# Third-branch gate matmuls interleaved with the attention loop: split into a wide and a narrow accumulation, with a new step pacing and a new Activation schedule

A Trainium2 kernel in raw Bass, reviewed for correctness before it was run.

## The reference

~~~python
import jax, jax.numpy as jnp
from jax import lax
import numpy as np
D_MODEL = 1024
BATCH = 1
SEQ = 512
DEPTH = 1
DEC_BATCH = 8
DEC_SEQ = 16
PAST_LEN = 256
CHUNK = 64
N_MEM = 256
H_A = 8
HD_A = 128
H_KV = 2
H_IDX = 16
D_IDX = 64
TOPK_MAX = 256
Q_BLOCK = 128
H_G = 4
DK_G = 128
DV_G = 256
GATE_RANK = 16
GATE_TEMP = 16.0
H_M = 4
HD_M = 256
N_GROUPS = 4
E_PER_GROUP = 8
N_EXPERTS = N_GROUPS * E_PER_GROUP
D_EXPERT = 256
TOP_E = 2
MOE_BLOCK = 128
N_BRANCH = 3
EPS = 1e-6
NEG_INF = -1e30
SPLITS = (H_A * HD_A, H_KV * HD_A, H_KV * HD_A,
          H_IDX * D_IDX, D_IDX, H_IDX,
          H_G * DK_G, H_G * DK_G, H_G * DV_G,
          GATE_RANK, H_G * DV_G,
          H_M * HD_M,
          N_BRANCH * D_MODEL)
D_IN = sum(SPLITS)
kernel_name = 'hybrid_stream_dsa_gla_hmoe'
def rmsnorm(x, g):
    xf = x.astype(jnp.float32)
    y = xf * lax.rsqrt(jnp.mean(xf * xf, axis=-1, keepdims=True) + EPS)
    return (y * g).astype(x.dtype)
def split_cols(p):
    parts = []
    off = 0
    for n in SPLITS:
        parts.append(p[..., off:off + n])
        off += n
    return parts
def dsa_attend(q, qi, wi, k, v, ki, q_pos, k_pos, top_k):
    B, Tq = q.shape[:2]
    rel = jax.nn.relu(jnp.einsum('bthd,bsd->bths', qi, ki) * D_IDX ** -0.5)
    score = jnp.einsum('bth,bths->bts', wi, rel).astype(jnp.float32)
    adm = (k_pos[None, :] // CHUNK) <= (q_pos[:, None] // CHUNK)
    score = jnp.where(adm[None], score, NEG_INF)
    sel_score, sel_idx = lax.top_k(score, top_k)
    valid = sel_score > NEG_INF * 0.5
    k_sel = jax.vmap(lambda kb, ib: kb[ib])(k, sel_idx)
    v_sel = jax.vmap(lambda vb, ib: vb[ib])(v, sel_idx)
    qg = q.reshape(B, Tq, H_KV, H_A // H_KV, HD_A)
    logits = jnp.einsum('btgrd,btkgd->btgrk', qg, k_sel).astype(jnp.float32) * HD_A ** -0.5
    logits = jnp.where(valid[:, :, None, None, :], logits, NEG_INF)
    prob = jax.nn.softmax(logits, axis=-1).astype(v.dtype)
    o = jnp.einsum('btgrk,btkgd->btgrd', prob, v_sel)
    return o.reshape(B, Tq, H_A * HD_A)
def gla_chunked(q, k, v, log_a, s0, chunk):
    B, T, H, DK = q.shape
    DV = v.shape[-1]
    n = T // chunk
    r = lambda t: t.reshape(B, n, chunk, H, t.shape[-1])
    q, k, v = r(q), r(k), r(v)
    b = jnp.cumsum(r(log_a.astype(jnp.float32)), axis=2)
    b_last = b[:, :, -1:]
    qe = q * jnp.exp(b).astype(q.dtype)
    ke = k * jnp.exp(-b).astype(k.dtype)
    kd = k * jnp.exp(b_last - b).astype(k.dtype)
    causal = jnp.tril(jnp.ones((chunk, chunk), dtype=bool))
    att = jnp.where(causal, jnp.einsum('bnihk,bnjhk->bnhij', qe, ke), 0.0).astype(v.dtype)
    o_intra = jnp.einsum('bnhij,bnjhv->bnihv', att, v)
    decay = jnp.exp(b_last[:, :, 0]).astype(s0.dtype)
    def step(S, xs):
        qe_c, kd_c, v_c, dec_c, oi_c = xs
        o = oi_c + jnp.einsum('bihk,bhkv->bihv', qe_c, S)
        S = S * dec_c[..., None] + jnp.einsum('bjhk,bjhv->bhkv', kd_c, v_c)
        return S, o
    xs = (jnp.moveaxis(qe, 1, 0), jnp.moveaxis(kd, 1, 0), jnp.moveaxis(v, 1, 0),
          jnp.moveaxis(decay, 1, 0), jnp.moveaxis(o_intra, 1, 0))
    s_fin, o = lax.scan(step, s0, xs)
    return jnp.moveaxis(o, 0, 1).reshape(B, T, H, DV), s_fin
def memory_kv(mem, mem_norm_g, w_mem_kv, mem_k_norm_g):
    B, M, _ = mem.shape
    kv = rmsnorm(mem, mem_norm_g) @ w_mem_kv
    mk = rmsnorm(kv[..., :H_M * HD_M].reshape(B, M, H_M, HD_M), mem_k_norm_g)
    mv = kv[..., H_M * HD_M:].reshape(B, M, H_M, HD_M)
    return mk, mv
def mem_attend(q, mk, mv):
    B, T = q.shape[:2]
    logits = jnp.einsum('bthd,bmhd->bhtm', q, mk).astype(jnp.float32) * HD_M ** -0.5
    prob = jax.nn.softmax(logits, axis=-1).astype(mv.dtype)
    return jnp.einsum('bhtm,bmhd->bthd', prob, mv).reshape(B, T, H_M * HD_M)
def hmoe(x, ffn_norm_g, w_group_router, b_group_router, w_expert_router, b_expert_router,
         w_exp_gate, w_exp_up, w_exp_down):
    B, T, D = x.shape
    n = B * T
    blk = MOE_BLOCK if n % MOE_BLOCK == 0 else n
    h = rmsnorm(x, ffn_norm_g).reshape(n // blk, blk, D)
    def mix(hb):
        g_logit = (hb @ w_group_router + b_group_router).astype(jnp.float32)
        g_prob = jax.nn.softmax(g_logit, axis=-1)
        g_idx = jnp.argmax(g_logit, axis=-1)
        g_w = jnp.take_along_axis(g_prob, g_idx[:, None], axis=-1)
        e_logit = (hb @ w_expert_router + b_expert_router).astype(jnp.float32)
        e_logit = e_logit.reshape(-1, N_GROUPS, E_PER_GROUP)
        e_logit = jnp.take_along_axis(e_logit, g_idx[:, None, None], axis=1)[:, 0]
        top_p, top_i = lax.top_k(jax.nn.softmax(e_logit, axis=-1), TOP_E)
        top_p = top_p / jnp.sum(top_p, axis=-1, keepdims=True)
        expert_id = g_idx[:, None] * E_PER_GROUP + top_i
        combine = jnp.sum(jax.nn.one_hot(expert_id, N_EXPERTS, dtype=jnp.float32)
                          * (g_w * top_p)[..., None], axis=1)
        hid = jax.nn.silu(jnp.einsum('nd,edf->nef', hb, w_exp_gate)) * jnp.einsum('nd,edf->nef', hb, w_exp_up)
        return jnp.einsum('nef,efd->nd', hid * combine[..., None].astype(hid.dtype), w_exp_down)
    return lax.map(mix, h).reshape(B, T, D)
def layer_forward(x, mem_k, mem_v, past_k, past_v, past_ki, s0, top_k,
                  attn_norm_g, w_in, q_norm_g, k_norm_g, idx_k_norm_g,
                  w_gla_gate_up, b_gla_gate_up, gla_out_norm_g, mem_q_norm_g,
                  w_branch_a, w_branch_g, w_branch_m, w_out, ffn_norm_g,
                  w_group_router, b_group_router, w_expert_router, b_expert_router,
                  w_exp_gate, w_exp_up, w_exp_down):
    B, T, _ = x.shape
    past = 0 if past_k is None else past_k.shape[1]
    h = rmsnorm(x, attn_norm_g)
    (qa, ka, va, qi, ki, wi, qg, kg, vg, g_lr, g_out, qm, g_branch) = split_cols(h @ w_in)
    qa = rmsnorm(qa.reshape(B, T, H_A, HD_A), q_norm_g)
    ka = rmsnorm(ka.reshape(B, T, H_KV, HD_A), k_norm_g)
    va = va.reshape(B, T, H_KV, HD_A)
    qi = qi.reshape(B, T, H_IDX, D_IDX)
    ki = rmsnorm(ki, idx_k_norm_g)
    wi = wi * H_IDX ** -0.5
    if past_k is None:
        k_all, v_all, ki_all = ka, va, ki
    else:
        k_all = jnp.concatenate([past_k, ka], axis=1)
        v_all = jnp.concatenate([past_v, va], axis=1)
        ki_all = jnp.concatenate([past_ki, ki], axis=1)
    q_pos = past + jnp.arange(T)
    k_pos = jnp.arange(past + T)
    if T % Q_BLOCK == 0:
        nb = T // Q_BLOCK
        to_blocks = lambda t: jnp.moveaxis(t.reshape((B, nb, Q_BLOCK) + t.shape[2:]), 1, 0)
        o_a = lax.map(lambda xs: dsa_attend(xs[0], xs[1], xs[2], k_all, v_all, ki_all, xs[3], k_pos, top_k),
                      (to_blocks(qa), to_blocks(qi), to_blocks(wi), q_pos.reshape(nb, Q_BLOCK)))
        o_a = jnp.moveaxis(o_a, 0, 1).reshape(B, T, H_A * HD_A)
    else:
        o_a = dsa_attend(qa, qi, wi, k_all, v_all, ki_all, q_pos, k_pos, top_k)
    qg = qg.reshape(B, T, H_G, DK_G) * DK_G ** -0.5
    kg = kg.reshape(B, T, H_G, DK_G)
    vg = vg.reshape(B, T, H_G, DV_G)
    log_a = jax.nn.log_sigmoid((g_lr @ w_gla_gate_up + b_gla_gate_up).astype(jnp.float32)) / GATE_TEMP
    log_a = log_a.reshape(B, T, H_G, DK_G)
    chunk = CHUNK if T % CHUNK == 0 else T
    o_g, s_new = gla_chunked(qg, kg, vg, log_a, s0, chunk)
    o_g = rmsnorm(o_g, gla_out_norm_g).reshape(B, T, H_G * DV_G) * jax.nn.silu(g_out)
    qm = rmsnorm(qm.reshape(B, T, H_M, HD_M), mem_q_norm_g)
    o_m = mem_attend(qm, mem_k, mem_v)
    gt = jax.nn.sigmoid(g_branch.reshape(B, T, N_BRANCH, D_MODEL))
    merged = (gt[:, :, 0] * (o_a @ w_branch_a) + gt[:, :, 1] * (o_g @ w_branch_g)
              + gt[:, :, 2] * (o_m @ w_branch_m))
    x1 = x + merged @ w_out
    y = x1 + hmoe(x1, ffn_norm_g, w_group_router, b_group_router, w_expert_router, b_expert_router,
                  w_exp_gate, w_exp_up, w_exp_down)
    return y, ka, va, ki, s_new
def setup_inputs(seed: int = 0) -> dict:
    key = jax.random.key(seed)
    ks = iter(jax.random.split(key, 48))
    nrm = lambda shape, scale=1.0: jax.random.normal(next(ks), shape, jnp.float32) * scale
    gain = lambda shape: 1.0 + 0.1 * nrm(shape)
    D = D_MODEL
    return {
        'x_prompt': nrm((BATCH, SEQ, D)),
        'x_sample': nrm((DEC_BATCH, DEC_SEQ, D)),
        'mem_prompt': nrm((BATCH, N_MEM, D)),
        'cache_k': nrm((DEPTH, DEC_BATCH, PAST_LEN, H_KV, HD_A)),
        'cache_v': nrm((DEPTH, DEC_BATCH, PAST_LEN, H_KV, HD_A)),
        'cache_idx_k': nrm((DEPTH, DEC_BATCH, PAST_LEN, D_IDX)),
        'state_gla': nrm((DEPTH, DEC_BATCH, H_G, DK_G, DV_G)),
        'cache_mem_k': nrm((DEPTH, DEC_BATCH, N_MEM, H_M, HD_M)),
        'cache_mem_v': nrm((DEPTH, DEC_BATCH, N_MEM, H_M, HD_M)),
        'attn_norm_g': gain((DEPTH, D)),
        'w_in': nrm((DEPTH, D, D_IN), D ** -0.5),
        'q_norm_g': gain((DEPTH, HD_A)),
        'k_norm_g': gain((DEPTH, HD_A)),
        'idx_k_norm_g': gain((DEPTH, D_IDX)),
        'w_gla_gate_up': nrm((DEPTH, GATE_RANK, H_G * DK_G), GATE_RANK ** -0.5),
        'b_gla_gate_up': nrm((DEPTH, H_G * DK_G), 0.1),
        'gla_out_norm_g': gain((DEPTH, DV_G)),
        'mem_norm_g': gain((DEPTH, D)),
        'w_mem_kv': nrm((DEPTH, D, 2 * H_M * HD_M), D ** -0.5),
        'mem_q_norm_g': gain((DEPTH, HD_M)),
        'mem_k_norm_g': gain((DEPTH, HD_M)),
        'w_branch_a': nrm((DEPTH, H_A * HD_A, D), (H_A * HD_A) ** -0.5),
        'w_branch_g': nrm((DEPTH, H_G * DV_G, D), (H_G * DV_G) ** -0.5),
        'w_branch_m': nrm((DEPTH, H_M * HD_M, D), (H_M * HD_M) ** -0.5),
        'w_out': nrm((DEPTH, D, D), D ** -0.5),
        'ffn_norm_g': gain((DEPTH, D)),
        'w_group_router': nrm((DEPTH, D, N_GROUPS), D ** -0.5),
        'b_group_router': nrm((DEPTH, N_GROUPS), 0.01),
        'w_expert_router': nrm((DEPTH, D, N_EXPERTS), D ** -0.5),
        'b_expert_router': nrm((DEPTH, N_EXPERTS), 0.01),
        'w_exp_gate': nrm((DEPTH, N_EXPERTS, D, D_EXPERT), D ** -0.5),
        'w_exp_up': nrm((DEPTH, N_EXPERTS, D, D_EXPERT), D ** -0.5),
        'w_exp_down': nrm((DEPTH, N_EXPERTS, D_EXPERT, D), D_EXPERT ** -0.5),
    }
def reference(x_prompt, x_sample, mem_prompt, cache_k, cache_v, cache_idx_k, state_gla,
              cache_mem_k, cache_mem_v, attn_norm_g, w_in, q_norm_g, k_norm_g, idx_k_norm_g,
              w_gla_gate_up, b_gla_gate_up, gla_out_norm_g, mem_norm_g, w_mem_kv,
              mem_q_norm_g, mem_k_norm_g, w_branch_a, w_branch_g, w_branch_m, w_out,
              ffn_norm_g, w_group_router, b_group_router, w_expert_router, b_expert_router,
              w_exp_gate, w_exp_up, w_exp_down):
    top_k_prompt = min(TOPK_MAX, x_prompt.shape[1] // 4)
    top_k_sample = min(TOPK_MAX, (cache_k.shape[2] + x_sample.shape[1]) // 4)
    y_p, y_s = x_prompt, x_sample
    kp, vp, kip, sp, mkp, mvp = [], [], [], [], [], []
    ks_, vs_, kis, ss = [], [], [], []
    for l in range(DEPTH):
        lw = (attn_norm_g[l], w_in[l], q_norm_g[l], k_norm_g[l], idx_k_norm_g[l],
              w_gla_gate_up[l], b_gla_gate_up[l], gla_out_norm_g[l], mem_q_norm_g[l],
              w_branch_a[l], w_branch_g[l], w_branch_m[l], w_out[l], ffn_norm_g[l],
              w_group_router[l], b_group_router[l], w_expert_router[l], b_expert_router[l],
              w_exp_gate[l], w_exp_up[l], w_exp_down[l])
        mk_p, mv_p = memory_kv(mem_prompt, mem_norm_g[l], w_mem_kv[l], mem_k_norm_g[l])
        s0 = jnp.zeros((x_prompt.shape[0], H_G, DK_G, DV_G), x_prompt.dtype)
        y_p, k_new, v_new, ki_new, s_new = layer_forward(y_p, mk_p, mv_p, None, None, None, s0,
                                                          top_k_prompt, *lw)
        kp.append(k_new); vp.append(v_new); kip.append(ki_new); sp.append(s_new)
        mkp.append(mk_p); mvp.append(mv_p)
        y_s, k_new, v_new, ki_new, s_new = layer_forward(y_s, cache_mem_k[l], cache_mem_v[l], cache_k[l],
                                                          cache_v[l], cache_idx_k[l], state_gla[l],
                                                          top_k_sample, *lw)
        ks_.append(k_new); vs_.append(v_new); kis.append(ki_new); ss.append(s_new)
    new_k_prompt = jnp.stack(kp)
    new_v_prompt = jnp.stack(vp)
    new_idx_k_prompt = jnp.stack(kip)
    new_state_gla_prompt = jnp.stack(sp)
    new_mem_k_prompt = jnp.stack(mkp)
    new_mem_v_prompt = jnp.stack(mvp)
    new_k_sample = jnp.stack(ks_)
    new_v_sample = jnp.stack(vs_)
    new_idx_k_sample = jnp.stack(kis)
    new_state_gla_sample = jnp.stack(ss)
    return (y_p, y_s, new_k_prompt, new_v_prompt, new_idx_k_prompt, new_state_gla_prompt,
            new_mem_k_prompt, new_mem_v_prompt, new_k_sample, new_v_sample, new_idx_k_sample,
            new_state_gla_sample)
_drawn_inputs = setup_inputs
def setup_inputs(seed=0):
    import zlib
    import numpy as np
    out = dict(_drawn_inputs(seed))
    spreads = {}
    factors = {}
    for name, (base, spread) in spreads.items():
        noise = np.random.default_rng([zlib.crc32(name.encode()), seed]).standard_normal(out[name].shape)
        drawn = base * np.exp(spread * noise) if base else spread * noise
        out[name] = __import__('jax').numpy.asarray(drawn.astype(out[name].dtype))
    for name, factor in factors.items():
        out[name] = (out[name] * factor).astype(out[name].dtype)
    return out
~~~

## The kernel before

This version failed with a data race:

~~~text
PsumBankConflict: PSUM bank conflict (core 0): Activation READ(ps5) and the earlier PE WRITE(ps5) both use PSUM bank 5, partitions 0-31, and nothing orders them: the earlier instruction is PE instruction #2299 and engine Activation is only synchronized with PE instructions through #2290. Two engines may not access one 2048-byte PSUM bank within the same 32-partition quadrant at the same time, reads included and whether or not their bytes overlap (here partitions 0-127 on PE and 0-127 on Activation): the bank is one single-ported RAM per partition and the hardware does not arbitrate. On trn2 the NEFF runs to completion and NRT reports TRAINIUM_NC_ERROR_TYPE_PSUM_COLLISION (NRT_EXEC_COMPLETED_WITH_ERR, code 1004), a colliding read can return corrupted data and a colliding Activation or DVE write is mostly dropped; measured for every pairing of a PE write, an Activation read or write and a DVE read or write in one block, clean across quadrants and across banks. Order the two with a semaphore wait, or put them on different banks. (neuron-cc's scheduler fences such pairs, in a pass concourse does not run; Tile serializes the accesses to each PSUM bank.)
Prior Instruction I-2907 :  PE Matmult out=[dt.float32@ps5_set+128:[[512, 128], [1, 128]]] in=[dt.float32@bulk_set+5888:[[24576, 128], [1, 128]], dt.float32@bulk_set+22272:[[24576, 128], [1, 128]]] start_tensor_calc=False stop_tensor_calc=False tile_size=(128, 128) tile_position=(0, 0) 
[cut]
~~~

Parts that the change does not touch are left out, as marked.

~~~python
from contextlib import ExitStack
import concourse.bass as bass
from concourse import mybir
F32 = mybir.dt.float32
I32 = mybir.dt.int32
U32 = mybir.dt.uint32
ALU = mybir.AluOpType
ACT = mybir.ActivationFunctionType
AX_X = mybir.AxisListType.X
P = 128
BANK = 512
CHUNK = 64
EPS = 1e-6
NEG = -1e30
TAKEN = -3e38
GATE_TEMP = 16.0
TOPK_MAX = 256
def build(nc, a, o):
    _, TP, D = a["x_prompt"].shape
    B, TB, _ = a["x_sample"].shape
    TS = B * TB
    PAST = a["cache_k"].shape[2]
    KV, HD = a["cache_k"].shape[3:]
    DI = a["cache_idx_k"].shape[3]
    M, HM, HDM = a["cache_mem_k"].shape[2:]
    HG, DK, DV = a["state_gla"].shape[2:]
    RANK = a["w_gla_gate_up"].shape[1]
    HA = a["w_branch_a"].shape[1] // HD
    NG = a["w_group_router"].shape[2]
    NE, _, DF = a["w_exp_gate"].shape[1:]
    EPG = NE // NG
    D_IN = a["w_in"].shape[2]
    HI = (D_IN - (HA + 2 * KV) * HD - DI - 2 * HG * DK - 2 * HG * DV - RANK - HM * HDM - 3 * D) // (DI + 1)
    KD = D // P
    T = TP + TS
    NTP = TP // P
    NT = T // P
    NM = M // P
    TOPK_P = min(TOPK_MAX, TP // 4)
    TOPK_S = min(TOPK_MAX, (PAST + TB) // 4)
    GQ = HA // KV
    PB = PAST // P
    KS = PAST + TS
    assert TS == P and TP == 4 * P and D == 8 * P and HD == P and DK == P and GQ == 4 and HM * HDM == D
    assert DI == 64 and HI == 16 and HG == 4 and DV == 256 and NM == 2 and PB == 2 and 4 * DF == D
    sizes = [HA * HD, KV * HD, KV * HD, HI * DI, DI, HI, HG * DK, HG * DK, HG * DV, RANK, HG * DV, HM * HDM, 3 * D]
    offs = [sum(sizes[:n]) for n in range(len(sizes))]
    (C_QA, C_KA, C_VA, C_QI, C_KI, C_WI, C_QG, C_KG, C_VG, C_LR, C_GO, C_QM, C_GB) = offs
    assert offs[-1] + sizes[-1] == D_IN
    CAP = 64
    N_PAIR = 2 * T
    N_OVER = N_PAIR // (CAP + 1)
    N_SLOT = NE + N_OVER
    M_OVER = (T - 1) // CAP
    slot_rows = nc.dram_tensor("slot_rows", [N_SLOT * CAP, D], F32, kind="Internal").ap()
# ... lines 56 to 65 left out
    with ExitStack() as ctx:
        def sb(name, words, dt=F32):
            return ctx.enter_context(nc.sbuf_tensor(name, [P, words], dt))
        def sem(name):
            return ctx.enter_context(nc.semaphore(name))
        HTW, MGW, RGW, TWW = KD * (T + M), KD * T, 2 * KD * BANK, 4 * KD * P
        EW = 3 * KD * DF
        NES = 4
# ... lines 74 to 90 left out
        work_w = [(t + 1) * P for t in range(NTP)] + [KS]
        work_all = sb("work_all", sum(work_w))
        work = [work_all[:, sum(work_w[:t]):sum(work_w[:t + 1])] for t in range(NT)]
        mix = sb("mix", 4 * T)
        sg = [mix[:, q * T:(q + 1) * T] for q in range(2)]
# ... lines 96 to 124 left out
        ps = [ctx.enter_context(nc.psum_tensor(f"ps{n}", [P, BANK], F32)) for n in range(8)]
# ... lines 126 to 184 left out
        NR = NG + NE
# ... lines 186 to 205 left out
        NPAIR = NE // 2
        NF = DF // P
# ... lines 208 to 243 left out
        kx_ok, KX = xn_ok, NT + NM
        qx_ok, QX = xT_full, 2 * (NT + NM)
        rso_ok, RSO = hT_ok, 2 * (NT + NM)
        sg_ok = [sem(f"sg_ok{q}") for q in range(2)]
        m_prod = [sem(f"m_prod{q}") for q in range(2)]
        merged_ok = sem("merged_ok")
        kvb_in = [sem(f"kvb_in{n}") for n in range(4)]
        vlate_in = [sem(f"vlate_in{n}") for n in range(3)]
        kmT_full, kmA_ok, av_full = (sem(n) for n in ("kmT_full", "kmA_ok", "av_full"))
        zq_ok, ZQ = kidT_full, 1
        kmD_ok, KMD = wd_ok, 1
        lms_full, LMS = glr_full, 1
        pms_ok, PMS = glr_ok, 1
        os_ok, OS = kiT_ok, 1
        osT_full, OST = kiw_full, NT
        osT_ok, OSTK = kiss_ok, NT
        lm_full, mmx_ok, pm_ok, pmn_ok, pmT_full, pmT_ok, om_full, om_ok = (
            sem(n) for n in ("lm_full", "mmx_ok", "pm_ok", "pmn_ok", "pmT_full", "pmT_ok", "om_full", "om_ok"))
        kcT_full, kcT_ok, lsT_full, lsT_ok = (sem(n) for n in ("kcT_full", "kcT_ok", "lsT_full", "lsT_ok"))
        lg_full, lg_ok, pr_ok, prn_ok, prT_full, prT_ok, oa_full, oa_ok = (
            sem(n) for n in ("lg_full", "lg_ok", "pr_ok", "prn_ok", "prT_full", "prT_ok", "oa_full", "oa_ok"))
        x1_ok, ssf_ok, h2_ok, h2T_full, h2T_ok, rt_full, rt_step = (
            sem(n) for n in ("x1_ok", "ssf_ok", "h2_ok", "h2T_full", "h2T_ok", "rt_full", "rt_step"))
        rank_full, pos_ok, scat = sem("rank_full"), sem("pos_ok"), sem("scat")
        gate_in, up_in, down_in = ([sem(f"{w}_in{s}") for s in range(2)] for w in ("gate", "up", "down"))
        (hsT_full, hsT_ok, gu_full, silu_ok, hid_ok, hidT_full, hidT_ok, dn_full, ysl_ok) = (
            sem(n) for n in ("hsT_full", "hsT_ok", "gu_full", "silu_ok", "hid_ok", "hidT_full", "hidT_ok", "dn_full", "ysl_ok"))
        ysl_out = [sem(f"ysl_out{n}") for n in range(2)]
        early_out, mem_out, kv_out, fill_ok = (sem(n) for n in ("early_out", "mem_out", "kv_out", "fill_ok"))
        yg_used = sem("yg_used")
        pe_seen = sem("pe_seen")
        out_done = sem("out_done")
        fills, items = [], []
        def plan(kind, weights, col, n_fill, tiles):
            for c in range(n_fill):
                for t in tiles:
                    items.append((kind, len(fills), t, c))
                fills.append((weights, col + c * BANK))
        every, mems = list(range(NT)), list(range(NM))
        plan("vg", w_in, C_VG, HG * DV // BANK, every)
        plan("mk", w_mem, 0, D // BANK, mems)
        plan("mv", w_mem, D, D // BANK, mems)
        plan("qm", w_in, C_QM, HM * HDM // BANK, every)
        plan("kv", w_in, C_KA, 1, every)
        plan("qa", w_in, C_QA, HA * HD // BANK, every)
        plan("out", w_out, 0, D // BANK, every)
        NORMED = ("mk", "qm", "kv", "qa")
        index = {kind: [n for n, it in enumerate(items) if it[0] == kind] for kind in ("vg", "mk", "mv", "qm", "kv", "qa", "out")}
        normed = [n for n, it in enumerate(items) if it[0] in NORMED]
        by_act = [n for n, it in enumerate(items) if it[0] in ("vg", "mv")]
        last_item = [max(n for n, it in enumerate(items) if it[1] == f) for f in range(len(fills))]
        N_CONST, N_GAINS, N_TABLES = 25, 8, 1
        N_IDENT = 3
        N_REL = (NT - 1) * HI
        def item_out(n):
            if n in normed:
                return qn_ok, normed.index(n) + 1
            if n in by_act:
                return n_free_act, by_act.index(n) + 1
            return x1_ok, index["out"].index(n) + 1
        def normed_before(kind):
            return normed.index(index[kind][-1]) + 1
        U_QI, U_QK, U_GO, U_MERGE = 1, 3, 5, [7, 11, 15]
        rows_in, ROWS_IN = tw_in[0:3], 16 * (U_MERGE[2] + 3)
        yg_in = st_in + kvb_in[0:2]
        YG_IN = [16 * B // 2, 16 * B // 2, 0] + [16 * 4, 16 * 3]
        def v_tile(b):
            if 4 <= b < 7:
                return vlate[b - 4], vlate_in[b - 4], 16
            return (kvb[0], kvb_in[0], 16 * 4) if b == 7 else (kvb[b], kvb_in[b], 16 * 3)
        def k_group(n):
            return (kmA_ok, n // 2 + 1) if n % 2 == 0 else (kmD_ok, KMD + n // 2 + 1)
        BR_GATE = [1, 2, 0]
        s_tiles = [NT - 1] + list(range(NTP))
        om_bank = (0, 1, 4, 5)
        steps_by = [12 + n + 1 + n // 5 + 1 for n in range(NT * HA)]
        gated_after = [min(n for n in range(NT * HA) if steps_by[n] >= KD * (g + 1)) for g in range(KD - 1)]
        gla_tiles = [NTP] + list(range(NTP))
        def round_of(r):
            e, hp, pp = 1 - r // 4, r // 2 % 2, r % 2
            return [(e, 2 * pp + q, 2 * hp + j) for j in range(2) for q in range(2)]
        def oT_bank(n):
            return {NT - 2: (6, 7), NT - 1: (0, 2)}.get(n, (0, 1))
        def o_part(n, h):
            return ps[3 + (2 * n + h // 2 + 2) % 3][:, (h % 2) * DV:(h % 2 + 1) * DV]
        block = ctx.enter_context(nc.Block())
        @block.sync
        def _(sp):
            for t in range(NT):
                sp.dma_start(xt[:, t, :], x_tile[t]).then_inc(x_in[min(t, 2)], 16)
            for m in range(NM):
                sp.dma_start(xt[:, NT + m, :], memx[m]).then_inc(x_in[2], 16)
            sp.dma_start(wsm[:, :, 0:DI + HI], w_in[:, :, C_KI:C_KI + DI + HI]).then_inc(wsm_in, 16)
            sp.dma_start(wsm[:, :, DI + HI:], w_in[:, :, C_LR:C_LR + RANK]).then_inc(wsm_in, 16)
            def narrow_job(col, u):
                with sp.Fori(0, 2) as i:
                    for s in range(4):
                        at = sp.snap(i * (4 * P) + (col + s * P))
                        sp.wait_ge(t_full[s], i + u)
                        sp.dma_start(tw[s], w_in[:, :, bass.ds(at, P)]).then_inc(tw_in[s], 16)
            def merge_job(br, u):
                with sp.Fori(0, 4) as i:
                    for q in range(2):
                        sp.wait_ge(t_full[2 * q + 1], i + u)
                        sp.dma_start(tw[2 * q + 1], w_br[br][:, :, bass.ds(i * (2 * P) + q * P, P)]).then_inc(tw_in[2 * q + 1], 16)
                        sp.wait_ge(t_full[2 * q], i + u)
                        sp.dma_start(tw[2 * q], w_in[:, :, bass.ds(i * (2 * P) + (C_GB + BR_GATE[br] * D + q * P), P)])\
                          .then_inc(tw_in[2 * q], 16)
            def wide_fill(f):
                if f >= 2:
                    sp.wait_ge(n_full, last_item[f - 2] + 1)
                src, col = fills[f]
                sp.dma_start(ring[f % 2], src[:, :, col:col + BANK]).then_inc(ring_in[f % 2], 16)
            narrow_job(C_QI, U_QI)
            wide_fill(0)
            wide_fill(1)
            narrow_job(C_QG, U_QK)
            narrow_job(C_GO, U_GO)
            for n, e in enumerate((1, 0)):
                sp.wait_ge(states_ok, 4 * (n + 1))
                for p in range(B // 2):
                    b = 2 * p + e
                    sp.dma_start(o["state_s"][0, b].rearrange("h k v -> k h v"), state_s[b]).then_inc(st_out[e], 16)
            sp.wait_ge(st_out[1], 16 * B // 2)
            merge_job(0, U_MERGE[0])
            sp.wait_ge(st_out[0], 16 * B // 2)
            for f in range(2, 8):
                wide_fill(f)
            merge_job(1, U_MERGE[1])
            for f in range(8, 11):
                wide_fill(f)
            for n in range(KD):
                s = n % 4
                sp.wait_ge(t_full[s], U_MERGE[2] + n // 4)
                c = C_GB + BR_GATE[2] * D + n * P
                sp.dma_start(tw[s], w_in[:, :, c:c + P]).then_inc(tw_in[s], 16)
            wide_fill(11)
            for n in range(KD):
                s = n % 4
                sp.wait_ge(t_full[s], U_MERGE[2] + 2 + n // 4)
                sp.dma_start(tw[s], w_br[2][:, :, n * P:(n + 1) * P]).then_inc(tw_in[s], 16)
            for q in range(2):
                sp.wait_ge(m_prod[q], 4 * 2 + 1 + 3)
            wide_fill(12)
            for s in range(4):
                sp.wait_ge(t_full[s], U_MERGE[2] + 4)
            sp.dma_start(g_ffn, a["ffn_norm_g"].partition_broadcast(P)).then_inc(rtw_in, 16)
            sp.dma_start(w_rt[:, :, 0:NG], a["w_group_router"][0].rearrange("(p k) g -> p k g", p=P)).then_inc(rtw_in, 16)
            sp.dma_start(w_rt[:, :, NG:NR], a["w_expert_router"][0].rearrange("(p k) g -> p k g", p=P)).then_inc(rtw_in, 16)
            sp.dma_start(b_rt[:, 0:NG], a["b_group_router"].partition_broadcast(P)).then_inc(rtw_in, 16)
            sp.dma_start(b_rt[:, NG:NR], a["b_expert_router"].partition_broadcast(P)).then_inc(rtw_in, 16)
            def load_gate_up(e):
# ... lines 396 to 436 left out
        def _(pe):
# ... lines 438 to 440 left out
            pe.wait_ge(const_ok, N_IDENT)
            for t in range(NT + NM):
                pe.wait_ge(xn_ok, t + 1)
                for h in range(2):
                    n = 2 * t + h
                    if n >= 2:
                        pe.wait_ge(hT_ok, n - 1)
                    for k in range(4):
                        last = tr(ps[n % 2][:, k * P:(k + 1) * P], xt[:, t, (4 * h + k) * P:(4 * h + k + 1) * P], ident)
                    last.then_inc(xT_full, 1)
            pe.wait_ge(hT_ok, 2 * (NT + NM))
            pe.wait_ge(wsm_in, 32)
            pe.wait_ge(const_ok, N_CONST)
            for t in range(NT):
                if t >= 2:
                    pe.wait_ge(kid_ok, t - 1)
                for k in range(KD):
                    last = mm(ps[2 + t % 2][:, 0:DI + HI], hT[:, k, t * P:(t + 1) * P], wsm[:, k, 0:DI + HI],
                              start=k == 0, stop=k == KD - 1)
                last.then_inc(kiw_full, 1)
            for k in range(KD):
                mm(ps[4][0:RANK, 0:TP], wsm[:, k, DI + HI:], hT[:, k, 0:TP], start=k == 0, stop=k == KD - 1)
            for k in range(KD):
                last = mm(ps[5][0:RANK, 0:TS], wsm[:, k, DI + HI:], hT[:, k, TP:T], start=k == 0, stop=k == KD - 1)
            last.then_inc(glr_full, 1)
            pe.wait_ge(kid_ok, NT)
            for t in range(NT):
                last = tr(ps[6 + t // 4][:, (t % 4) * P:(t % 4 + 1) * P], kid[:, t, :], ident)
            last.then_inc(kidT_full, 1)
            def narrow_job(u):
                with pe.Fori(0, 2) as i:
                    for s in range(4):
                        b = 2 * (s % 2)
                        pe.wait_ge(tw_in[s], i * 16 + u * 16)
                        if s >= 2:
                            pe.wait_ge(t_free[s - 2], i + (u + 1))
                        else:
                            pe.wait_ge(t_free[s + 2], i + u)
                        for k in range(KD):
                            mm(ps[b][:, 0:TP], tw[s][:, k, :], hT[:, k, 0:TP], start=k == 0, stop=k == KD - 1)
                            last = mm(ps[b + 1][:, 0:TS], tw[s][:, k, :], hT[:, k, TP:T], start=k == 0, stop=k == KD - 1)
                        last.then_inc(t_full[s], 1)
            def merge_job(u, m, ready, before_branch=None):
                src = (goT, qmT)[m]
                def block_step(i, q):
                    pe.wait_ge(m_prod[q], i + (4 * m + 1))
                    pe.wait_ge(tw_in[2 * q], i * 16 + u * 16)
                    for k in range(KD):
                        mm(ps[4 * q + 1][:, 0:TP], tw[2 * q][:, k, :], hT[:, k, 0:TP], start=k == 0, stop=k == KD - 1)
                        last = mm(ps[4 * q + 3][:, 0:TS], tw[2 * q][:, k, :], hT[:, k, TP:T],
                                  start=k == 0, stop=k == KD - 1)
                    last.then_inc(t_full[2 * q], 1)
                    if type(i) is int and q == 0:
                        if before_branch is not None:
                            before_branch()
                        pe.wait_ge(*ready)
                    pe.wait_ge(tw_in[2 * q + 1], i * 16 + u * 16)
                    for k in range(KD):
                        mm(ps[4 * q][:, 0:TP], tw[2 * q + 1][:, k, :], src[:, k, 0:TP], start=k == 0, stop=k == KD - 1)
                        last = mm(ps[4 * q + 2][:, 0:TS], tw[2 * q + 1][:, k, :], src[:, k, TP:T],
                                  start=k == 0, stop=k == KD - 1)
                    last.then_inc(t_full[2 * q + 1], 1)
                for q in range(2):
                    block_step(0, q)
                with pe.Fori(0, 3) as i:
                    for q in range(2):
                        block_step(pe.snap(i + 1), q)
            def gate_steps():
                for n in range(KD):
                    s, bank, small = n % 4, ps[7 - n % 2], ps[5][:, (n % 2) * TS:(n % 2 + 1) * TS]
                    pe.wait_ge(tw_in[s], 16 * (U_MERGE[2] + n // 4))
                    if n >= 2:
                        pe.wait_ge(sg_ok[n % 2], 8 + n // 2)
                    for k in range(KD):
                        mm(bank[:, 0:TP], tw[s][:, k, :], hT[:, k, 0:TP], start=k == 0, stop=k == KD - 1)
                        last = mm(small, tw[s][:, k, :], hT[:, k, TP:T], start=k == 0, stop=k == KD - 1)
                        if k == KD - 1:
                            last.then_inc(t_full[s], 1)
                        yield
            def branch_a():
                for n in range(KD):
                    s, q = n % 4, n % 2
                    pe.wait_ge(m_prod[q], 4 * 2 + 1 + n // 2)
                    pe.wait_ge(tw_in[s], 16 * (U_MERGE[2] + 2 + n // 4))
                    for k in range(KD):
                        mm(ps[4 * q][:, 0:TP], tw[s][:, k, :], qaT[:, k, 0:TP], start=k == 0, stop=k == KD - 1)
                        last = mm(ps[4 * q + 2][:, 0:TS], tw[s][:, k, :], qaT[:, k, TP:T], start=k == 0, stop=k == KD - 1)
                    last.then_inc(t_full[s], 1)
            def item_transposes(n):
                kind, _, t, c = items[n]
                j = normed.index(n)
                src = {"mk": mkn[:, t % NM, c * BANK:(c + 1) * BANK], "kv": kn[:, t, :]}.get(kind, qn[j % 2])
                pe.wait_ge(qn_ok, j + 1)
                if j >= 2:
                    pe.wait_ge(qT_ok, j - 1)
                for k in range(KV if kind == "kv" else 4):
                    last = tr(ps[6 + j % 2][:, k * P:(k + 1) * P], src[:, k * P:(k + 1) * P], ident)
                last.then_inc(qT_full, 1)
            def project(kinds, hooks={}, before_last=None):
                lag = None
                for n, (kind, f, t, c) in enumerate(items):
                    if kind not in kinds:
                        continue
                    if n in hooks:
                        hooks[n]()
                    lhs, tok = (merged, t * P) if kind == "out" else (hT, t * P + T * (kind in ("mk", "mv")))
                    if f != items[n - 1][1] or n == 0:
                        pe.wait_ge(ring_in[f % 2], 16 * (f // 2 + 1))
                    if n >= 2:
                        pe.wait_ge(*item_out(n - 2))
                    for k in range(KD):
                        last = mm(ps[4 + n % 2][:, :], lhs[:, k, tok:tok + P], ring[f % 2][:, k, :],
                                  start=k == 0, stop=k == KD - 1)
                    last.then_inc(n_full, 1)
                    if lag is not None:
                        item_transposes(lag)
                    lag = n if n in normed else None
                if lag is not None and before_last is not None:
                    before_last()
                if lag is not None:
                    item_transposes(lag)
            narrow_job(U_QI)
            pe.wait_ge(kiT_ok, 1)
            pe.wait_ge(glr_ok, 1)
            for s in (2, 3):
                pe.wait_ge(t_free[s], U_QI + 2)
            n = 0
            for t in range(1, NT):
                lo, hi = (TP, T) if t == NTP else (0, (t + 1) * P)
                for h in range(HI):
                    r = DI * (h % 2)
                    if n >= 3:
                        pe.wait_ge(rel_ok[n % 3], n // 3)
                    mm(ps[4 + n % 3][:, 0:hi - lo], qiT[r:r + DI, h // 2, t * P:(t + 1) * P], kiT[r:r + DI, lo:hi],
                       start=True, stop=True).then_inc(sc_full[n % 3], 1)
                    n += 1
            pe.wait_ge(ci_in, 16 * 2 * B)
            for g in range(4):
                if g >= 2:
                    pe.wait_ge(ciT_ok, g - 1)
                for j in range(4):
                    b, s = (4 * g + j) // PB, (4 * g + j) % PB
                    last = tr(ps[g % 2][:, j * P:(j + 1) * P], ci[:, b, s, :], ident)
                last.then_inc(ciT_full, 1)
            pe.wait_ge(wd_ok, 1)
            for g in range(4):
                if g >= 2:
                    pe.wait_ge(ciT_ok, 4 + g - 1)
                mm(ps[2 + g % 2][:, :], ones, wdiag[:, 4 * g:4 * g + 4, :], start=True, stop=True).then_inc(ciT_full, 1)
            pe.wait_ge(ciT_ok, 8)
            for b in range(B):
                if b >= 2:
                    pe.wait_ge(scs_ok, b - 1)
                for s in range(PB):
# ... lines 595 to 812 left out
            merge_job(U_MERGE[1], 1, (osT_ok, OSTK + 2))
            for q in range(2):
                pe.wait_ge(m_prod[q], 8 + 1)
            gates = gate_steps()
            def first_gates():
                pe.wait_ge(qT_ok, normed_before("qa") - 1)
                for n in range(4):
                    next(gates)
            project(("kv", "qa"), before_last=first_gates)
            pe.wait_ge(qT_ok, normed_before("qa"))
            pe.wait_ge(kc_in, 16 * B)
            for b in range(B):
                next(gates)
                if b >= 2:
                    pe.wait_ge(kcT_ok, b - 1)
                for k in range(KV):
                    for s in range(PB):
                        last = tr(ps[b % 2][:, (k * PB + s) * P:(k * PB + s + 1) * P], kc[:, b, s, k * P:(k + 1) * P], ident)
                last.then_inc(kcT_full, 1)
            pe.wait_ge(kcT_ok, B)
            for k in range(KV):
                for s in range(PB):
                    n = k * PB + s
                    dst = ps[(2, 3, 4, 0)[n]][:, :].rearrange("p (h t) -> p h t", h=GQ)
                    for b in range(B):
                        last = mm(dst[:, :, b * TB:(b + 1) * TB], kcT[:, b, k, s * P:(s + 1) * P],
                                  qaT[:, k * GQ:(k + 1) * GQ, TP + b * TB:TP + (b + 1) * TB], start=True, stop=True)
                    last.then_inc(lsT_full, 1)
            pe.wait_ge(lsT_ok, KV * PB)
            pe.wait_ge(vc_in, 16 * B)
            def attend_transposes(n):
                j, h = n // HA, n % HA
                t = s_tiles[j]
                nb = work_w[t] // P
                pe.wait_ge(prn_ok, n + 1)
                if n >= 2:
                    pe.wait_ge(prT_ok, n - 1)
                for s in range(nb):
                    last = tr(ps[2 + n % 2][:, s * P:(s + 1) * P], pr[n % 3][:, s * P:(s + 1) * P], ident)
                last.then_inc(prT_full, 1)
            def attend_values(n):
                if n % GQ < GQ - 1:
                    return
                t, k, w = s_tiles[n // HA], n % HA // GQ, n // GQ
                nb = work_w[t] // P
                pe.wait_ge(prT_ok, n + 1)
                if w:
                    pe.wait_ge(oa_ok, w)
                dst = ps[4]
                pT = paT[w % 2]
                if t < NTP:
                    for s in range(nb):
                        last = mm(dst[:, :], va[:, s, k * P:(k + 1) * P], pT[:, s, :, :], start=s == 0, stop=s == nb - 1)
                else:
                    mm(dst[:, :], va[:, NTP, k * P:(k + 1) * P], pT[:, PB, :, :], start=True, stop=False)
                    out = dst[:, :].rearrange("p (h t) -> p h t", h=GQ)
                    for b in range(B):
                        for s in range(PB):
                            last = mm(out[:, :, b * TB:(b + 1) * TB], kc[:, b, s, k * P:(k + 1) * P],
                                      pT[:, s, :, b * TB:(b + 1) * TB], start=False, stop=(b, s) == (B - 1, PB - 1))
                last.then_inc(oa_full, 1)
            n = 0
            for j, t in enumerate(s_tiles):
                for h in range(HA):
                    k = h // GQ
                    dst = ps[n % 2]
                    if n >= 2:
                        pe.wait_ge(lg_ok, n - 1)
                    if t < NTP:
                        last = mm(dst[:, 0:work_w[t]], qaT[:, h, t * P:(t + 1) * P], kT[:, k, 0:work_w[t]], start=True, stop=True)
                    else:
                        for s in range(PB):
                            tr(dst[:, s * P:(s + 1) * P], lsT[:, k, s, h % GQ, :], ident)
                        last = mm(dst[:, PAST:KS], qaT[:, h, TP:T], kT[:, k, TP:T], start=True, stop=True)
                    last.then_inc(lg_full, 1)
                    for _ in range(1 + (n % 5 < 1)):
                        next(gates)
                    if n >= 3:
                        attend_values(n - 3)
                    if n >= 2:
                        attend_transposes(n - 2)
                    n += 1
            attend_transposes(n - 2)
            next(gates)
            attend_transposes(n - 1)
            next(gates)
            attend_values(n - 1)
            for _ in gates:
                pass
            pe.wait_ge(oa_ok, NT * KV)
            branch_a()
            for q in range(2):
                pe.wait_ge(m_prod[q], 12 + 1)
            pe.wait_ge(merged_ok, 16)
            project(("out",))
            n = 0
            for t in range(NT):
                pe.wait_ge(h2_ok, t + 1)
                for h in range(2):
                    if n >= 2:
                        pe.wait_ge(h2T_ok, n - 1)
                    for k in range(4):
                        last = tr(ps[n % 2][:, k * P:(k + 1) * P], h2[:, t, (4 * h + k) * P:(4 * h + k + 1) * P], ident)
                    last.then_inc(h2T_full, 1)
                    n += 1
            pe.wait_ge(h2T_ok, 2 * NT)
            pe.wait_ge(rtw_in, 5 * 16)
            for t in range(NT):
                for k in range(KD):
                    last = mm(ps[2][:, t * NR:(t + 1) * NR], h2T[:, k, t * P:(t + 1) * P], w_rt[:, k, :],
                              start=k == 0, stop=k == KD - 1)
            last.then_inc(rt_full, 1)
            pe.wait_ge(rt_step, 2)
            for t in range(NT):
                for s in range(t + 1):
                    mm(ps[3][:, t * NE:(t + 1) * NE], before if s == t else ones, hot_both[:, s, :], start=s == 0, stop=s == t)
            for s in range(NT):
                last = mm(ps[3][:, NT * NE:(NT + 1) * NE], ones, hot_both[:, s, :], start=s == 0, stop=s == NT - 1)
            last.then_inc(rank_full, 1)
            pe.wait_ge(pos_ok, 1)
            def rows_transposed(n):
                if n:
                    pe.wait_ge(hsT_ok, 2 * n)
                pe.wait_ge(rows_in[n % 3], ROWS_IN + 16 * (n // 3 + 1))
                for g in range(2):
                    for k in range(4):
                        last = tr(ps[g][:, k * P:(k + 1) * P], hs[n % 3][:, (4 * g + k) * P:(4 * g + k + 1) * P], ident)
                    last.then_inc(hsT_full, 1)
            def gate_up(n):
                s = n % 2
                if n >= 2:
                    pe.wait_ge(hid_ok, n - 1)
                pe.wait_ge(hsT_ok, 2 * (n + 1))
                for c, w, landed in ((0, ew_gate, gate_in[s]), (DF, ew_up, up_in[s])):
                    pe.wait_ge(landed, 32 * (n // 2 + 1))
                    for k in range(KD):
                        for j in range(2):
                            r = slice(j * CAP, (j + 1) * CAP)
                            last = mm(ps[2 + s][r, c:c + DF], hsT[s][:, k, r], w[2 * s + j][:, k, :], start=k == 0, stop=k == KD - 1)
                last.then_inc(gu_full, 1)
            def hid_transposed(n):
                pe.wait_ge(hid_ok, n + 1)
                if n >= 2:
                    pe.wait_ge(hidT_ok, n - 1)
                for f in range(NF):
                    last = tr(ps[4 + n % 2][:, f * P:(f + 1) * P], hid[n % 2][:, f * P:(f + 1) * P], ident)
                last.then_inc(hidT_full, 1)
            def down(n):
                s = n % 2
                pe.wait_ge(hidT_ok, n + 1)
                pe.wait_ge(down_in[s], 32 * (n // 2 + 1))
# ... lines 964 to 1010 left out
        def _(act):
# ... lines 1012 to 1015 left out
            for t in range(NT + NM):
                act.wait_ge(x_in[min(t, 2)], 16 if t < 2 else 16 * (NT + NM - 2))
                if t:
                    act.wait_ge(ss_ok, t)
# ... lines 1020 to 1044 left out
            def gates(u, m):
                with act.Fori(0, 4) as i:
                    for q in range(2):
                        act.wait_ge(m_prod[q], i + (4 * m + 1))
                        act.wait_ge(t_full[2 * q], i + (u + 1))
                        go(sg[q][:, 0:TP], ps[4 * q + 1][:, 0:TP], ACT.Sigmoid)
                        go(sg[q][:, TP:T], ps[4 * q + 3][:, 0:TS], ACT.Sigmoid).then_inc(sg_ok[q], 1)
            def gate_exp(n):
                act.wait_ge(t_full[n % 4], U_MERGE[2] + 1 + n // 4)
                go(gexp[n][:, 0:TP], ps[7 - n % 2][:, 0:TP], ACT.Exp, scale=-1.0)
                go(gexp[n][:, TP:T], ps[5][:, (n % 2) * TS:(n % 2 + 1) * TS], ACT.Exp, scale=-1.0).then_inc(sg_ok[n % 2], 1)
            def item_transposed(n):
                kind, _, t, c = items[n]
# ... lines 1058 to 1233 left out
            def attend_transposed(n):
                nb, w = work_w[s_tiles[n // HA]] // P, n // GQ
                act.wait_ge(prT_full, n + 1)
                if w >= 2:
                    act.wait_ge(oa_full, w - 1)
                go(paT[w % 2][:, 0:nb, n % GQ, :], ps[2 + n % 2][:, 0:nb * P].rearrange("p (s t) -> p s t", t=P), ACT.Copy)\
                    .then_inc(prT_ok, 1)
            for n in range(NT * HA):
                w = work_w[s_tiles[n // HA]]
                act.wait_ge(lg_ok, n + 1)
                if n >= 3:
# ... lines 1245 to 1247 left out
                if n >= 2:
                    attend_transposed(n - 2)
                if n in gated_after:
                    gate_exp(gated_after.index(n))
            for n in (NT * HA - 2, NT * HA - 1):
                attend_transposed(n)
            gate_exp(KD - 1)
# ... lines 1255 to 1294 left out
        def _(dve):
# ... lines 1296 to 1387 left out
            for t in range(NT):
                dve.wait_ge(z_full, t + 1)
                link(v.tensor_scalar(la[:, t, :], ps[6 + t % 2][:, :], 0.0, None, ALU.min))
                v.scalar_tensor_tensor(zabs[:, t, :], la[:, t, :], -2.0, ps[6 + t % 2][:, :], ALU.mult, ALU.add)\
                    .then_inc(z_ok, 1)
# ... lines 1393 to 1463 left out
            def merge(u, m):
                with dve.Fori(0, 4) as i:
                    for q in range(2):
                        dve.wait_ge(sg_ok[q], i + (4 * m + 1))
                        dve.wait_ge(t_full[2 * q + 1], i + (u + 1))
                        sum_ = merged[:, bass.ds(i * 2 + q, 1), :]
# ... lines 1470 to 1550 left out
            def attend_max(n):
                t = s_tiles[n // HA]
                dve.wait_ge(lg_full, n + 1)
                if n >= 3:
# ... lines 1555 to 1563 left out
            attend_max(0)
            for n in range(NT * HA):
                w = work_w[s_tiles[n // HA]]
                if n + 1 < NT * HA:
                    attend_max(n + 1)
                dve.wait_ge(pr_ok, n + 1)
# ... lines 1570 to 1574 left out
            for n in range(KD):
                s, q = n % 4, n % 2
                dve.wait_ge(sg_ok[q], 8 + n // 2 + 1)
                link(v.tensor_scalar(gexp[n], gexp[n], 1.0, None, ALU.add))
                link(v.reciprocal(gexp[n], gexp[n]))
# ... lines 1580 to 1599 left out
            def first_index(out, x, top, w):
                c = r_tmp[:, :, 0:w]
                link(v.tensor_tensor(c, x, per(top, w), ALU.not_equal))
                link(v.scalar_tensor_tensor(c, c, 1000.0, iota_e[:, :, 0:w], ALU.mult, ALU.add))
                link(v.tensor_reduce(out, c, AX_X, ALU.min))
            dve.wait_ge(rt_full, 1)
            link(v.tensor_tensor(lt, ps[2][:, 0:NT * NR].rearrange("p (t c) -> p t c", t=NT),
# ... lines 1607 to 1654 left out
            link(v.tensor_reduce(ovs, big, AX_X, ALU.add))
            link(v.tensor_scalar(ovs, ovs, float(NE - 1), None, ALU.min))
            v.tensor_copy(rti[0:1, 0:N_OVER], ovs[0:1, :])
            v.tensor_copy(rti[0:1, N_OVER:N_OVER + 1], incl[0:1, NE - 1:NE]).then_inc(pos_ok, 1)
# ... lines 1659 to 1852 left out
_INS = ["x_prompt", "x_sample", "mem_prompt", "cache_k", "cache_v", "cache_idx_k", "state_gla", "cache_mem_k",
# ... lines 1854 to 1857 left out
_OUTS = [("y_p", "x_prompt"), ("y_s", "x_sample"), ("k_p", None), ("v_p", None), ("ki_p", None), ("state_p", None),
         ("mk_p", None), ("mv_p", None), ("k_s", None), ("v_s", None), ("ki_s", None), ("state_s", "state_gla")]
def kernel(**inputs):
# ... lines 1861 to 1874 left out
    a = {n: nc.dram_tensor(f"in_{n}", arrays[n].shape, F32, kind="ExternalInput").ap() for n in _INS}
    o = {}
    for n, like in _OUTS:
        shape = arrays[like].shape if like else shapes[n]
        o[n] = nc.dram_tensor(f"out_{n}", shape, F32, kind="ExternalOutput").ap()
# ... lines 1880 to 1883 left out
~~~

## The change

The gate projections of the last branch are spread through the attention loop so that TensorE has work while softmax runs on the other engines. Each gate now finishes its 512-token accumulation first. It then waits until the previous gate's exponentials have been taken, and only then writes its 128-token part into the shared bank `ps5`. A gate therefore has ten steps instead of eight, and the number of steps per attention head and the points where Activation takes the exponentials are recomputed to match.

~~~diff
--- before.py
+++ after.py
@@ -315,10 +315,10 @@
             return (kmA_ok, n // 2 + 1) if n % 2 == 0 else (kmD_ok, KMD + n // 2 + 1)
         BR_GATE = [1, 2, 0]
         s_tiles = [NT - 1] + list(range(NTP))
         om_bank = (0, 1, 4, 5)
-        steps_by = [12 + n + 1 + n // 5 + 1 for n in range(NT * HA)]
-        gated_after = [min(n for n in range(NT * HA) if steps_by[n] >= KD * (g + 1)) for g in range(KD - 1)]
+        steps_by = [12 + sum(1 + (i % 3 > 0) for i in range(n + 1)) for n in range(NT * HA)]
+        gated_after = [min(n for n in range(NT * HA) if steps_by[n] >= (KD + 2) * (g + 1)) for g in range(KD - 1)]
         gla_tiles = [NTP] + list(range(NTP))
         def round_of(r):
             e, hp, pp = 1 - r // 4, r // 2 % 2, r % 2
             return [(e, 2 * pp + q, 2 * hp + j) for j in range(2) for q in range(2)]
@@ -512,12 +512,17 @@
                     if n >= 2:
                         pe.wait_ge(sg_ok[n % 2], 8 + n // 2)
                     for k in range(KD):
                         mm(bank[:, 0:TP], tw[s][:, k, :], hT[:, k, 0:TP], start=k == 0, stop=k == KD - 1)
+                        yield
+                    if n:
+                        pe.wait_ge(sg_ok[(n - 1) % 2], 8 + (n - 1) // 2 + 1)
+                    for k in range(KD):
                         last = mm(small, tw[s][:, k, :], hT[:, k, TP:T], start=k == 0, stop=k == KD - 1)
                         if k == KD - 1:
                             last.then_inc(t_full[s], 1)
-                        yield
+                        if k % 4 == 3:
+                            yield
             def branch_a():
                 for n in range(KD):
                     s, q = n % 4, n % 2
                     pe.wait_ge(m_prod[q], 4 * 2 + 1 + n // 2)
@@ -884,9 +889,9 @@
                         for s in range(PB):
                             tr(dst[:, s * P:(s + 1) * P], lsT[:, k, s, h % GQ, :], ident)
                         last = mm(dst[:, PAST:KS], qaT[:, h, TP:T], kT[:, k, TP:T], start=True, stop=True)
                     last.then_inc(lg_full, 1)
-                    for _ in range(1 + (n % 5 < 1)):
+                    for _ in range(1 + (n % 3 > 0)):
                         next(gates)
                     if n >= 3:
                         attend_values(n - 3)
                     if n >= 2:
~~~

## The check

The check is the build for the chip, then a run in the instruction-level simulator with its race detector on. The run must end, and the outputs must be finite and agree with the reference within bounds. The ways it can end:

A. it passes
B. a data race: two accesses to the same memory (SBUF, PSUM or DRAM) that nothing orders, a PSUM bank conflict among them
C. a semaphore race: a wait that different increments can meet, or an increment or clear that is not ordered with a wait and can change what the wait sees
D. deadlock or hang: instructions wait on each other for ever, whether the build finds the cycle, the simulator stops, or the run times out
E. NaN or inf turns up in an output or on the way
F. wrong values: finite, but they differ from the reference by more than the check allows
G. a read of memory that was never written or still holds another tile's data, or an access out of bounds
H. the build refuses the kernel: no space, an operand or instruction that the hardware rules do not allow, or a check of the builder such as low-precision accumulation
I. the chip stops the program with an error

## The review, before the run

Sizes used: KD=8, NT=5, HA=8, so 40 attention steps. U_MERGE[2]=15, TP=512, TS=128.

**Step count.** Each gate yields 8 times in the wide loop and twice in the narrow one (`k % 4 == 3`), so there are 80 yields. The calls are 4 in `first_gates`, 8 in the `kc` loop, 40+26=66 in the attention loop (14 of the 40 n are multiples of 3), and 2 after it. The total is 80, so no `next` runs off the generator.

**Activation schedule.** `steps_by` runs 13, 15, 17, 18, 20, and so on up to 78. `gated_after` becomes [0, 4, 10, 16, 22, 28, 34], all distinct. Gate g ends on call 10(g+1), which for gates 1 to 6 is inside that PE iteration and for gate 0 comes before it.

**Deadlock.** The narrow part of gate n starts on call 10n+9, which falls at n = 4, 10, 16, 22, 28, 34 and then after the loop. It waits for `gate_exp(n-1)`, issued at Activation steps 0, 4, 10, 16, 22, 28, 34. Each of those needs only PE work from an earlier iteration. The wide start on call 10n+1 waits for `gate_exp(n-2)`, which is older still. No cycle.

**`sg_ok` counts.** Two merges give 8 per semaphore, and `gate_exp(n)` brings it to 8+n//2+1. The new wait `8 + (n - 1) // 2 + 1` on `sg_ok[(n - 1) % 2]` names exactly `gate_exp(n-1)`.

**`ps5`.** Narrow n is written after `gate_exp(n-1)` has read. `gate_exp(n)` reads after `t_full`, which sits on the last narrow matmul. The reported conflict is closed. The start flag on narrow n clears bits of the whole bank, but the other half has already been consumed. Before gate 0, item 41 used `ps5`, and `item_transposes(41)` waits for its `qn_ok`.

**`ps6`/`ps7` between gates.** Gate n+2 waits for `gate_exp(n)`. At entry, `ps7` is covered by `qT_ok` ≥ 28 and `ps6` by `qT_ok` ≥ 29.

**Weights.** Gates wait for `tw_in` at 16·15 and 16·16, `branch_a` at 16·17 and 16·18. `t_full` goes 15, 17, 19. The loads agree, and `ROWS_IN`=288 still holds.

**`ps6` after the last gate.** This is the place to trust least. Gate 7 uses `bank = ps[7 - n % 2]`, which is `ps6`, and `gate_exp(7)` reads `ps[7 - n % 2][:, 0:TP]` on Activation. That call is the last one, after `attend_transposed(39)`.

`branch_a` with n=1 writes `ps[4 * q + 2][:, 0:TS]`, which is also `ps6`. The PE waits between gate 7 and that write are:
- `prT_ok` ≥ 40, incremented by `attend_transposed(39)`, before `gate_exp(7)` in Activation's order.
- `oa_ok` ≥ 10. The evacuation of `ps4` is not shown. Activation's visible loop has little room for it, and its explicit `act.wait_ge(oa_full, w - 1)` suggests another engine does it, so most likely VectorE before its gate loop.
- `m_prod[1]` ≥ 4·2+1 = 9, already reached at the end of the second merge.
- `tw_in[1]` ≥ 272, whose load waits only for PE's `t_full[1]` ≥ 17.

None of these carries `sg_ok[1]` = 12. VectorE waits for that value only at its n=7, long after `branch_a` n=1. The PE write and the Activation read of bank 6 on all 128 partitions therefore appear unordered. In practice Activation probably reads first, but the detector works on ordering rather than on time. The old version had the same hole and stopped earlier, on `ps5`.

The Trainium skill's PSUM — Partial Sum Buffer page says two engines must be kept apart per bank and quadrant, whatever bytes they touch. Here the bytes overlap as well.

**Other `branch_a` banks.** `ps0` is covered by `prn_ok`, `ps2` by `prT_ok`, `ps4` by `oa_ok`. `ps5` is next written by `project(("out",))`, after `m_prod` ≥ 13.

**Numerics.** Only the order of matmuls across groups changes. The sigmoid as 1/(1+exp(-x)) is untouched.

Chances: A 0.19, B 0.72, C 0.01, D 0.02, E 0.01, F 0.02, G 0.01, H 0.01, I 0.01.

Forecast: B

## The result

The version failed with a data race.

~~~text
PsumBankConflict: PSUM bank conflict (core 0): PE WRITE(ps6) and the earlier Activation READ(ps6) both use PSUM bank 6, partitions 0-31, and nothing orders them: the earlier instruction is Activation instruction #494 and engine PE is only synchronized with Activation instructions through #493. Two engines may not access one 2048-byte PSUM bank within the same 32-partition quadrant at the same time, reads included and whether or not their bytes overlap (here partitions 0-127 on Activation and 0-127 on PE): the bank is one single-ported RAM per partition and the hardware does not arbitrate. On trn2 the NEFF runs to completion and NRT reports TRAINIUM_NC_ERROR_TYPE_PSUM_COLLISION (NRT_EXEC_COMPLETED_WITH_ERR, code 1004), a colliding read can return corrupted data and a colliding Activation or DVE write is mostly dropped; measured for every pairing of a PE write, an Activation read or write and a DVE read or write in one block, clean across quadrants and across banks. Order the two with a semaphore wait, or put them on different banks. (neuron-cc's scheduler fences such pairs, in a pass concourse does not run; Tile serializes the accesses to each PSUM bank.)
Prior Instruction I-6031 : ACT Activation wait:S[t_full3]>=17 out=[dt.float32@arena_set+17792:[[20480, 128], [1, 512]]] in=[dt.float32@ps6_set:[[512, 128], [1, 512]], 0, -1, 0] func=ActivationFunctionType.Exp 
Current Instruction I-3390 :  PE Matmult out=[dt.float32@ps6_set:[[512, 128], [1, 128]]] in=[dt.float32@arena_set+512:[[20480, 128], [1, 128]], dt.float32@bulk_set+21504:[[24576, 128], [1, 128]]] start_tensor_calc=True stop_tensor_calc=False tile_size=(128, 128) tile_position=(0, 0) 
~~~

## The repair

A later version passed the same check. Against the failing version:

~~~diff
--- before.py
+++ after.py
@@ -520,18 +520,20 @@
                         last = mm(small, tw[s][:, k, :], hT[:, k, TP:T], start=k == 0, stop=k == KD - 1)
                         if k == KD - 1:
                             last.then_inc(t_full[s], 1)
                         if k % 4 == 3:
                             yield
             def branch_a():
                 for n in range(KD):
                     s, q = n % 4, n % 2
                     pe.wait_ge(m_prod[q], 4 * 2 + 1 + n // 2)
+                    if n == 1:
+                        pe.wait_ge(sg_ok[1], 12)
                     pe.wait_ge(tw_in[s], 16 * (U_MERGE[2] + 2 + n // 4))
                     for k in range(KD):
                         mm(ps[4 * q][:, 0:TP], tw[s][:, k, :], qaT[:, k, 0:TP], start=k == 0, stop=k == KD - 1)
                         last = mm(ps[4 * q + 2][:, 0:TS], tw[s][:, k, :], qaT[:, k, TP:T], start=k == 0, stop=k == KD - 1)
                     last.then_inc(t_full[s], 1)
             def item_transposes(n):
                 kind, _, t, c = items[n]
                 j = normed.index(n)
                 src = {"mk": mkn[:, t % NM, c * BANK:(c + 1) * BANK], "kv": kn[:, t, :]}.get(kind, qn[j % 2])
~~~

## Why

**The two instructions.** The tool's prior instruction is an Activation `Exp` that waits on `S[t_full3]>=17` and reads 512 columns of `ps6`. `gate_exp(n)` waits `act.wait_ge(t_full[n % 4], U_MERGE[2] + 1 + n // 4)`. With `U_MERGE[2]` = 15, a wait on `t_full[3]` for 17 needs n % 4 = 3 and n // 4 = 1, so n = 7. Its source is `ps[7 - n % 2]`, which is `ps[6]`.

The current instruction is a PE matmul into the first 128 columns of `ps6` with `start_tensor_calc=True`. In `branch_a`, `ps[4 * q + 2][:, 0:TS]` is `ps[6]` when q = 1. The first such trip is n = 1, at k = 0.

**Why nothing orders them.** On Activation, `gate_exp(KD - 1)` comes after `attend_transposed(39)`. On PE, these waits stand between gate 7 and the write, beside `oa_ok` ≥ 9 in `attend_values(39)`, which the later wait for 10 includes:

- `attend_values(39)` waits `prT_ok` ≥ 40, which `attend_transposed(39)` raises just before `gate_exp(7)`.
- `pe.wait_ge(oa_ok, NT * KV)` waits for 10. Its increments are in lines left out, but the tool shows that it brings no later Activation work.
- `m_prod[1]` ≥ 9 was already waited for before the gates, in `pe.wait_ge(m_prod[q], 8 + 1)`.
- `tw_in[1]` ≥ 272 follows a load that waits on `t_full[1]` ≥ 17, a PE increment. Trip n = 0 waits in the same way on `m_prod[0]` and `tw_in[0]`.

So PE knows of Activation only up to the last attention copy. This fits "only synchronized with Activation instructions through #493", with #494 as the read of `ps6`.

**What the change did.** The new wait before the narrow part orders each `ps5` write after the previous gate's exponentials. That pair is not reported again, and the later version passes with the wait still in place. The `ps6` hole was not new: `branch_a` and the final `gate_exp(KD - 1)` are the same in the version before. That run stopped earlier, on `ps5`.

**The repair.** Before trip n = 1 it adds `pe.wait_ge(sg_ok[1], 12)`. The two merges give `sg_ok[1]` 8 increments, and gates 1, 3, 5 and 7 give one each, so 12 is reached only by the second instruction of `gate_exp(7)`. That one follows the `ps6` read on the same engine.

Trip n = 0 uses `ps0` and `ps2` and needs no such wait. Trips 3, 5 and 7 come later on PE and are covered. No cycle arises, because `gate_exp(7)` needs `t_full[3]` = 17, which PE has raised before `branch_a`. This is a real ordering, so it cures the fault, and the check passed with it.

The pacing lines `steps_by` and `gated_after`, `n % 3 > 0` and the ten-step split are unchanged by the repair. They have nothing to do with this conflict.

**Not settled.** The simulator issued the read before the write. No run shows whether the two overlapped in time, or whether any value would have been wrong.

## On a chip

Yes, it could do harm. By the Trainium skill's PSUM page, a TensorE write and a ScalarE read of one bank and quadrant at the same time raise a collision error (status 1004), and the reader mostly gets wrong data; by the code, a write that came wholly first would also replace the gate's logits in columns 0 to 127, which both use. Nothing shown says how often the two would meet on a chip.

## The review in hindsight

The forecast and the named place were both right. The deciding step was to leave the `ps5` question once it was closed and follow the last gate past the end of the loop: gate 7 lands in `ps6`, and `branch_a` n=1 writes `ps[4 * q + 2][:, 0:TS]`, "which is also `ps6`". The review then listed the PE waits in between, apart from those of trip n = 0 and `oa_ok` ≥ 9 in `attend_values(39)`, and found that "None of these carries `sg_ok[1]` = 12". That is the very wait the repair adds.

One link was inferred. The line that raises `oa_ok` is left out, and the review took the `ps4` evacuation to be "most likely VectorE". It said so, and the tool's "only synchronized with Activation instructions through #493" confirms what mattered, that `oa_ok` brings PE nothing as late as the `ps6` read. The review also saw that the version before had the same hole and had merely stopped earlier.

## What to carry to other kernels

When a race report names one bank, check the other banks that the same producer and consumer share, because the run stops at the first conflict and may hide a second. In software-pipelined work, follow the last trip past the loop: inside the loop a later trip's wait protects the bank, but after the last trip the next job needs a wait that covers the read. List every wait between the last read and the next write, and ask of each which instruction raises it. An increment made just before the read does not cover the read.
